# A change to a kernel

A Trainium2 kernel in Tile. Each change is traced through the code before it is run; then its result is given, and at the end why.

## The inputs

From the reference program:

~~~python
D_MODEL = 2048
BATCH = 1
SEQ = 256
DEPTH = 2
MEM_LEN = 256
A_WIDTH = D_MODEL // 2
B_WIDTH = D_MODEL - A_WIDTH
DIFF_HEAD_DIM = 64
DIFF_HEADS = B_WIDTH // (2 * DIFF_HEAD_DIM)
CONF_KERNEL = 31
SHORT_KERNEL = 3
C_WIDTH = D_MODEL
X_HEADS = 4
X_HEAD_DIM = D_MODEL // X_HEADS
D_FF = 4 * D_MODEL
Q_BLOCK = 128
EPS = 1e-6
N_EVEN = (DEPTH + 1) // 2
N_ODD = DEPTH // 2
EVEN_IN = 2 * A_WIDTH + 3 * B_WIDTH
ODD_IN = 3 * C_WIDTH
kernel_name = "hybrid_conformer_diffattn_shortconv_trunk"
_drawn_inputs = setup_inputs
def setup_inputs(seed: int = 0) -> dict:
    key = jax.random.key(seed)
    ks = iter(jax.random.split(key, 32))
    f32 = jnp.float32
    def dense(shape):
        return jax.random.normal(next(ks), shape, f32) * (shape[-2] ** -0.5)
    def gain(shape):
        return 1.0 + 0.02 * jax.random.normal(next(ks), shape, f32)
    def small(shape, scale=0.02):
        return scale * jax.random.normal(next(ks), shape, f32)
    return {
        "x": jax.random.normal(next(ks), (BATCH, SEQ, D_MODEL), f32),
        "mem": jax.random.normal(next(ks), (BATCH, MEM_LEN, D_MODEL), f32),
        "mem_norm_g": gain((D_MODEL,)),
        "final_norm_g": gain((D_MODEL,)),
        "mix_norm_g": gain((DEPTH, D_MODEL)),
        "xattn_norm_g": gain((DEPTH, D_MODEL)),
        "mlp_norm_g": gain((DEPTH, D_MODEL)),
        "even_w_in": dense((N_EVEN, D_MODEL, EVEN_IN)),
        "conv_a_w": jax.random.normal(next(ks), (N_EVEN, CONF_KERNEL, A_WIDTH), f32) * (CONF_KERNEL ** -0.5),
        "conv_a_b": small((N_EVEN, A_WIDTH)),
        "ln_a_g": gain((N_EVEN, A_WIDTH)),
        "ln_a_b": small((N_EVEN, A_WIDTH)),
        "lambda_q1": small((N_EVEN, DIFF_HEAD_DIM), 0.1),
        "lambda_k1": small((N_EVEN, DIFF_HEAD_DIM), 0.1),
        "lambda_q2": small((N_EVEN, DIFF_HEAD_DIM), 0.1),
        "lambda_k2": small((N_EVEN, DIFF_HEAD_DIM), 0.1),
        "subln_g": gain((N_EVEN, 2 * DIFF_HEAD_DIM)),
        "even_w_out": dense((N_EVEN, D_MODEL, D_MODEL)),
        "odd_w_in": dense((N_ODD, D_MODEL, ODD_IN)),
        "conv_c_w": jax.random.normal(next(ks), (N_ODD, SHORT_KERNEL, C_WIDTH), f32) * (SHORT_KERNEL ** -0.5),
        "odd_w_out": dense((N_ODD, C_WIDTH, D_MODEL)),
        "xq_w": dense((DEPTH, D_MODEL, D_MODEL)),
        "xk_w": dense((DEPTH, D_MODEL, D_MODEL)),
        "xv_w": dense((DEPTH, D_MODEL, D_MODEL)),
        "xo_w": dense((DEPTH, D_MODEL, D_MODEL)),
        "mlp_w1": dense((DEPTH, D_MODEL, D_FF)),
        "mlp_w2": dense((DEPTH, D_FF, D_MODEL)),
    }
def setup_inputs(seed=0):
    import zlib
    import numpy as np
    out = dict(_drawn_inputs(seed))
    spreads = {}
    factors = {'mem_norm_g': 8.0,
     'final_norm_g': 8.64,
     'xattn_norm_g': 8.0,
     'ln_a_g': 5.048,
     'ln_a_b': 5.844,
     'lambda_q2': 8.0,
     'subln_g': 4.264,
     'mlp_norm_g': 3.345}
    for name, (base, spread) in spreads.items():
        noise = np.random.default_rng([zlib.crc32(name.encode()), seed]).standard_normal(out[name].shape)
        drawn = base * np.exp(spread * noise) if base else spread * noise
        out[name] = __import__('jax').numpy.asarray(drawn.astype(out[name].dtype))
    for name, factor in factors.items():
        out[name] = (out[name] * factor).astype(out[name].dtype)
    return out
~~~

## The kernel

This version passes the check below. Parts that the changes do not touch are left out, as marked.

~~~python
from contextlib import ExitStack
import numpy as np
import concourse.bass as bass
import concourse.tile as tile
from concourse import mybir
from concourse.masks import make_identity
from concourse._compat import with_exitstack
F32 = mybir.dt.float32
F32R = mybir.dt.float32r
I32 = mybir.dt.int32
AF = mybir.ActivationFunctionType
ALU = mybir.AluOpType
AX = mybir.AxisListType
P = 128
D = 2048
S = 256
NC = D // P
AW = 1024
NA = AW // P
H1 = 8
XH = 4
EPS = 1e-6
LAM0 = 0.2
NEG = -3.0e38
CK = 31
VEC = {}
# ... lines 27 to 34 left out
NV = _n
NG = VEC["conv_a_b"]
@with_exitstack
def trunk(ctx: ExitStack, tc: tile.TileContext, d):
    nc = tc.nc
    T, G = nc.tensor, nc.gpsimd
    inorder = [False]
    class Engine:
        def __init__(self, engine, token):
            self.engine, self.token = engine, token
        def __getattr__(self, name):
            def call(*a, **k):
                i = getattr(self.engine, name)(*a, **k)
                if inorder[0]:
                    tc.stamp_issue_order_token(i.ins, self.token)
                return i
            return call
    V, A = Engine(nc.vector, "dve"), Engine(nc.scalar, "act")
    head = ctx.enter_context(tc.tile_pool(name="head", bufs=1))
    xpool = ctx.enter_context(tc.tile_pool(name="xpool", bufs=1))
    half = ctx.enter_context(tc.tile_pool(name="half", bufs=13))
    wraw = ctx.enter_context(tc.tile_pool(name="wraw", bufs=4))
    wspl = ctx.enter_context(tc.tile_pool(name="wspl", bufs=3))
    tmp = ctx.enter_context(tc.tile_pool(name="tmp", bufs=2))
    const = ctx.enter_context(tc.tile_pool(name="const", bufs=1))
    small = ctx.enter_context(tc.tile_pool(name="small", bufs=4))
    gvec = head.tile([P, NG], F32, name="gvec")
    mrbc = head.tile([P, S], F32, name="mrbc")
    head.tile([P, 480 - NG - S], F32, name="rest")
    brow = small.tile([P, 2], F32, name="brow", bufs=1)
    small.tile([P, 88], F32, name="even", bufs=1)
    pools = {}
    BUFS = {"att": {"t32": 7, "rb": 3, "sq": 2}, "mlp": {"t32": 2, "rb": 1}}
    def scratch(tag, name, shape=(P, S)):
        return pools[pools["now"]].tile(list(shape), F32, tag=tag, name=name, bufs=BUFS[pools["now"]][tag])
    ps_mm = ctx.enter_context(tc.tile_pool(name="ps_mm", bufs=4, space=bass.MemoryType.PSUM))
    ps_at = ctx.enter_context(tc.tile_pool(name="ps_at", bufs=3, space=bass.MemoryType.PSUM))
    ps_nm = ctx.enter_context(tc.tile_pool(name="ps_nm", bufs=1, space=bass.MemoryType.PSUM))
    def f(ap):
        return ap.bitcast(F32)
    x = xpool.tile([P, NC, S], F32, name="x")
    nc.sync.dma_start(out=gvec, in_=d["vec"][:, :NG])
    vec = const.tile([P, NV - NG], F32, name="vec")
    ident = const.tile([P, P], F32, name="ident")
    make_identity(nc, ident)
    onec = {}
    for n in (2048, 1024, 128):
        onec[n] = const.tile([P, 1], F32, name=f"onec{n}")
        G.memset(onec[n], 1.0 / n)
    idle = half.tile([P, 512], F32R, tag="half", name="idle")
    V.memset(f(idle), 0.0)
    rest = ps_nm.tile([P, 512], F32, tag="nm", name="rest")
    for _ in range(11):
        T.matmul(rest, idle[:, :P], idle, start=True, stop=True)
    zero = small.tile([P, 1], F32, name="zero", bufs=1)
    V.memset(zero, 0.0)
    A.copy(zero, zero)
    def col(name, c=0):
        i = VEC[name] + c
        return gvec[:, i:i + 1] if i < NG else vec[:, i - NG:i - NG + 1]
    neglam = const.tile([P, 1], F32, name="neglam")
    subg = const.tile([P, 1], F32, name="subg")
    def load_vec():
        nc.sync.dma_start(out=vec, in_=d["vec"][:, NG:])
        lv = vec[:, VEC["lam"] - NG:VEC["lam"] - NG + 256].rearrange("p (a b) -> p a b", a=4)
        lp = scratch("t32", "lp")[:, :128].rearrange("p (a b) -> p a b", a=2)
        V.tensor_tensor(lp, lv[:, 0:4:2], lv[:, 1:4:2], op=ALU.mult)
        ls = small.tile([P, 2], F32, name="ls", bufs=1)
        V.reduce_sum(out=ls, in_=lp, axis=AX.X)
        le = small.tile([P, 2], F32, name="le", bufs=1)
        A.activation(le, ls, AF.Exp)
        V.tensor_tensor(neglam, le[:, 1:2], le[:, 0:1], op=ALU.subtract)
        V.tensor_scalar(neglam, neglam, -LAM0, None, op0=ALU.add)
        V.tensor_scalar(subg, col("subln_g"), 1.0 - LAM0, None, op0=ALU.mult)
    GRP = 2
# ... lines 110 to 112 left out
    END = 1 << 30
    background, stages = [], []
    rate, calls, strict = [0], [0], [False]
    def ordered(i, token):
        tc.stamp_issue_order_token(i.ins, token)
    def later(fn, lag=4):
        background.append((calls[0] + lag, fn))
    def stage(delay, fn):
        stages.append((calls[0] + delay, fn))
    def run_later(n, upto):
        while n and background and background[0][0] <= upto:
            background.pop(0)[1]()
            n -= 1
    def run_stages(upto):
        while True:
            due = [e for e in stages if e[0] <= upto]
            if not due:
                return
            stages.remove(due[0])
            due[0][1]()
    def mm(*a, **k):
        i = T.matmul(*a, **k)
        if strict[0]:
            ordered(i, "pe")
    def transpose(**k):
        i = T.transpose(**k)
        if strict[0]:
            ordered(i, "pe")
    def weights(src):
# ... lines 142 to 144 left out
        raw = wraw.tile([P, 1024], F32, tag="raw", name="raw")
        hi = wspl.tile([P, 1024], F32R, tag="whi", name="whi")
        lo = wspl.tile([P, 1024], F32R, tag="wlo", name="wlo", bufs=4)
# ... lines 148 to 153 left out
        return hi, lo
    def wide_piece(ps, hi, lo, act, k, first, last):
        w = [slice(j * P, (j + 1) * P) for j in range(8)]
        for j in range(7 if last else 8):
            mm(ps, hi[:, w[j]], act.both(k + j), start=first and j == 0, stop=False)
        for j in range(8):
            mm(ps[:, :S], lo[:, w[j]], act.hi(k + j), start=False, stop=False)
        if last:
            mm(ps, hi[:, w[7]], act.both(k + 7), start=False, stop=True)
    def proj_group(srcs, act, order=(0, 1)):
        pp = [ps_mm.tile([P, 512], F32, tag="mm", name="mm") for _ in srcs]
        for g in order:
            if g == order[-1] and len(srcs) > 1:
                run_stages(END)
            for src, ps in zip(srcs, pp):
                hi, lo = weights(src[:, g * 1024:(g + 1) * 1024])
                first, last = g == order[0], g == order[-1]
                wide_piece(ps, hi, lo, act, g * 8, first, last)
        return pp
    def long_run(ps, h, l, act):
        w = [slice(j * P, (j + 1) * P) for j in range(8)]
        for k in range(15):
            mm(ps, h[k // 8][:, w[k % 8]], act.both(k), start=k == 0, stop=False)
        for k in range(16):
            mm(ps[:, :S], l[k // 8][:, w[k % 8]], act.hi(k), start=False, stop=False)
        mm(ps, h[1][:, w[7]], act.both(15), start=False, stop=True)
        return ps
    def proj_long(src, act):
        ps = ps_mm.tile([P, 512], F32, tag="mm", name="mm")
        h, l = zip(*[weights(src[:, g * 1024:(g + 1) * 1024]) for g in range(2)])
        return long_run(ps, h, l, act)
    def proj(src, act):
        return proj_group([src], act)[0]
    def summed(ps):
        t = tmp32("sum")
        A.copy(t, ps[:, S:])
        V.tensor_tensor(t, ps[:, :S], t, op=ALU.add)
        return t
    def proj_rows(src, xh, xl, before=None):
        pp = [ps_mm.tile([P, 512], F32, tag="mm", name="mmr") for _ in range(2)]
# ... lines 194 to 205 left out
    class Act:
        def __init__(self, nch, name):
            self.t = [half.tile([P, 4, 2, S], F32R, tag="half", name=name) for _ in range(nch // 4)]
        def hi(self, k):
            return self.t[k // 4][:, k % 4, 0]
        def lo(self, k):
            return self.t[k // 4][:, k % 4, 1]
        def both(self, k):
            return self.t[k // 4][:, k % 4].rearrange("p a s -> p (a s)")
        def put(self, k, src):
            A.copy(self.hi(k), src)
            V.tensor_tensor(self.lo(k), src, f(self.hi(k)), op=ALU.subtract)
        def put2(self, k, src):
            t, src = self.t[k // 4][:, k % 4:k % 4 + 2], src.rearrange("p (a s) -> p a s", a=2)
            A.copy(t[:, :, 0], src)
            V.tensor_tensor(t[:, :, 1], src, f(t[:, :, 0]), op=ALU.subtract)
        def put_scaled(self, k, src, g):
            A.activation(self.hi(k), src, AF.Copy, scale=g)
            V.scalar_tensor_tensor(self.lo(k), src, g, f(self.hi(k)), op0=ALU.mult, op1=ALU.subtract)
    def joined(*acts):
        a = Act(0, "")
        a.t = [t for b in acts for t in b.t]
        return a
    def mean_rows(acc, n, pool=None, tag="nm"):
        ps = (pool or ps_nm).tile([P, 512], F32, tag=tag, name="nmr")
        for t in range(2):
            mm(ps[:, t:t + 1], acc[:, t * P:(t + 1) * P], onec[n], start=True, stop=True)
        return ps[:, 0:2]
    def spread(rows):
        ps = ps_nm.tile([P, 512], F32, tag="nm", name="nmb")[:, :S]
        for t in range(2):
            transpose(out=ps[:, t * P:(t + 1) * P], in_=rows[:, t:t + 1].broadcast_to([P, P]), identity=ident)
        return ps
    def rstd_rows(acc, n, pool=None, name="rrow", rows=None, late=None):
        v = small.tile([P, 2], F32, tag="rs_v", name="rs_v")
        V.tensor_scalar(v, mean_rows(acc, n), EPS, None, op0=ALU.add)
        if rows is not None:
            V.scalar_tensor_tensor(v, rows, 1.0 / n, v, op0=ALU.mult, op1=ALU.add)
        if late is not None:
            V.tensor_tensor(v, mean_rows(late, n, ps_mm, "mm"), v, op=ALU.add)
        return rsqrt(v, 2, pool, name)
    def rsqrt(v, w, pool=None, name="rrow"):
        y = (pool or small).tile([P, w], F32, tag=f"{name}{w}", name=name, bufs=4 if w == 2 and not pool else 1)
        V.tensor_scalar(y.bitcast(I32), v.bitcast(I32), -0.5, float(0x5F3759DF), op0=ALU.mult, op1=ALU.add)
        V.tensor_scalar(v, v, -0.5, None, op0=ALU.mult)
        t = small.tile([P, w], F32, tag=f"rs_t{w}", name="rs_t", bufs=2 if w == 2 else 1)
        for _ in range(3):
            V.tensor_tensor(t, y, y, op=ALU.mult)
            V.tensor_tensor(t, t, v, op=ALU.mult)
            V.scalar_tensor_tensor(y, t, 1.5, y, op0=ALU.add, op1=ALU.mult)
        return y
    def to_sbuf(ps, pool=None, name="rb"):
        r = pool.tile([P, S], F32, tag=name, name=name) if pool else scratch("rb", name)
        A.copy(r, ps)
        return r
    def rstd(acc, n, rows=None):
        return to_sbuf(spread(rstd_rows(acc, n, rows=rows)))
    class SumSq:
        def __init__(self):
            self.acc = tmp.tile([P, S], F32, tag="accsq", name="accsq")
            self.first, self.rows = True, None
        def add(self, src):
            if self.first:
                A.activation(self.acc, src, AF.Square)
                self.first = False
                return
            sq = scratch("sq" if pools["now"] == "att" else "t32", "sq")
            A.activation(sq, src, AF.Square)
            V.tensor_tensor(self.acc, self.acc, sq, op=ALU.add)
    def tmp32(name="t32"):
        return scratch("t32", name)
    def residual(k, ps, nxt, ss, gname):
        for i in range(2):
            V.tensor_tensor(x[:, k], x[:, k], ps[:, i * S:(i + 1) * S], op=ALU.add)
        if nxt is not None:
            nxt.put_scaled(k, x[:, k], col(gname, k))
        if ss is not None:
            ss.add(x[:, k])
        if gname == "final_norm_g" and ss is not None:
            A.activation(x[:, k], x[:, k], AF.Copy, scale=col(gname, k))
    def softmax_rows(src, width, scale):
        mx = small.tile([P, 1], F32, tag="mx", name="mx")
        V.reduce_max(out=mx, in_=src, axis=AX.X)
        nm = small.tile([P, 1], F32, tag="nmx", name="nmx")
        V.tensor_scalar(nm, mx, -scale, None, op0=ALU.mult)
        return softmax_from(src, nm, width, scale)
    def softmax_from(src, bias, width, scale):
        p = pools["att"].tile([P, S], F32, tag="pexp", name="pexp", bufs=4)
        sm = small.tile([P, 1], F32, tag="psum", name="psum")
        A.activation(p[:, :width], src, AF.Exp, bias=bias, scale=scale, accum_out=sm)
        inv = small.tile([P, 1], F32, tag="pinv", name="pinv")
        V.reciprocal(inv, sm)
        return p, inv
    mem_r = {}
    def even_mixer():
        xa, ss = Act(NC, "xn"), SumSq()
        w = d["even_in"]
        mask = pools["att"].tile([P, 2, P], F32, name="mask", bufs=1)
        G.memset(mask, 0.0)
        G.affine_select(out=mask[:, 1], in_=mask[:, 1], compare_op=ALU.is_ge, fill=-NEG, base=0,
                        pattern=[[-1, P]], channel_multiplier=1)
        def load_x(g):
            nc.sync.dma_start(out=x[:, 2 * g:2 * g + 2], in_=d["xT"][:, 2 * g:2 * g + 2])
            for k in (2 * g, 2 * g + 1):
                xa.put_scaled(k, x[:, k], col("mix0", k))
                stage(4, lambda k=k: ss.add(x[:, k]))
            if g == 7:
                stage(6, x_rows)
        rr = {}
        def x_rows():
            rr["col"] = rstd_rows(ss.acc, D, const, "rcol")
            stage(2, x_spread)
        def x_spread():
            rr["bc"] = to_sbuf(spread(rr["col"]))
        vh = half.tile([P, 2, AW], F32R, tag="half", name="vh")
        vl = half.tile([P, 2, AW], F32R, tag="half", name="vl")
# ... lines 322 to 332 left out
        orig = half.tile([P, H1, S], F32, tag="half", name="orig")
        def qk(c, hl, name, sign):
            t = summed(proj(w[2 * NA + c], xa))
            V.scalar_tensor_tensor(t, t, sign, r, op0=ALU.mult, op1=ALU.mult)
            A.copy(hl[:, 0], t)
            V.tensor_tensor(hl[:, 1], t, f(hl[:, 0]), op=ALU.subtract)
            return hl
        m, mss = Act(NC, "mem"), SumSq()
        ov = small.tile([P, 2 * H1], F32, tag="ov", name="ov", bufs=1)
        def scores(h, q, k):
            pr = {}
            banks = [ps_at.tile([P, 512], F32, tag="at", name="sc") for _ in range(2)]
# ... lines 345 to 353 left out
            for t in range(2):
                wd = (t + 1) * P
                for c in range(2):
                    sc = tmp32("scm")
                    mn = small.tile([P, 1], F32, tag="mx", name="mn")
# ... lines 359 to 370 left out
        def turn(h, pr):
            pt = ps_at.tile([P, 512], F32, tag="at", name="ptd")
            for t in range(2):
                for kt in range(t + 1):
                    o = kt * S + t * P
                    transpose(out=pt[:, o:o + P], in_=pr[t, 0][0][:, kt * P:(kt + 1) * P], identity=ident)
            ahl = pools["att"].tile([P, 2, 512], F32R, tag="pt", name="ahl")
            G.memset(f(ahl[:, :, S:S + P]), 0.0)
            for o, n in ((0, S), (S + P, P)):
                A.copy(ahl[:, 0, o:o + n], pt[:, o:o + n])
                V.tensor_tensor(ahl[:, 1, o:o + n], pt[:, o:o + n], f(ahl[:, 0, o:o + n]), op=ALU.subtract)
            stage(D2, lambda: heads_out(h, ahl))
        def heads_out(h, ahl):
            po = ps_at.tile([P, 512], F32, tag="at", name="po")[:, :S]
            hs = slice(h * P, (h + 1) * P)
            for kt in range(2):
                o = slice(kt * S, (kt + 1) * S)
                mm(po, vh[:, kt, hs], ahl[:, 0, o], start=kt == 0, stop=False)
                mm(po, vl[:, kt, hs], ahl[:, 0, o], start=False, stop=False)
                mm(po, vh[:, kt, hs], ahl[:, 1, o], start=False, stop=kt == 1)
            osq = scratch("sq", "osq")
            A.activation(osq, po, AF.Square)
            A.activation(orig[:, h], po, AF.Copy, scale=subg)
            stage(D3, lambda: head_mean(h, osq))
        def head_mean(h, osq):
            V.tensor_scalar(ov[:, 2 * h:2 * h + 2], mean_rows(osq, P), EPS, None, op0=ALU.add)
            if h == H1 - 1:
                stage(1, heads_norm)
        def heads_norm():
            orow = rsqrt(ov, 2 * H1)
            rr["co"] = Act(H1, "co")
            for h in range(H1):
                stage(3 + 2 * h, lambda h=h: head_norm(h, orow))
        def head_norm(h, orow):
            on = tmp32("on")
            V.tensor_tensor(on, orig[:, h], to_sbuf(spread(orow[:, 2 * h:2 * h + 2])), op=ALU.mult)
            rr["co"].put(h, on)
        def mem_rows():
            mem_r["col"] = rstd_rows(mss.acc, D, const, "mrcol")
            stage(3, mem_spread)
        def mem_spread():
            A.copy(mrbc, spread(mem_r["col"]))
        mem_r["bc"] = mrbc
        def head(h):
            mem_piece(m, mss, h)
            if h == H1 - 1:
                stage(4, mem_rows)
            qkt = pools["att"].tile([P, 2, 2, S], F32R, tag="pt", name="dqk")
            q, k = qk(h, qkt[:, 0], "dq", -0.125), qk(H1 + h, qkt[:, 1], "dk", 1.0)
            stage(D0, lambda h=h, q=q, k=k: scores(h, q, k))
        a = half.tile([P, NA, S], F32, tag="half", name="a")
        cv = half.tile([P, NA, S], F32, tag="half", name="cv")
        lsum = pools["att"].tile([P, S], F32, tag="lsum", name="lsum", bufs=1)
# ... lines 424 to 431 left out
            def tap(c=c, i=i, j=CK - 1):
                s = CK - 1 - j
                if not s:
                    ordered(V.tensor_scalar(cv[:, c], a[:, c], col("conv_a_w", i + j), col("conv_a_b", c),
                                            op0=ALU.mult, op1=ALU.add), "lo")
                else:
                    ordered(V.scalar_tensor_tensor(cv[:, c, s:], a[:, c, :S - s], col("conv_a_w", i + j),
                                                   cv[:, c, s:], op0=ALU.mult, op1=ALU.add), "lo")
            def total(c=c):
                if c == 0:
                    V.tensor_copy(lsum, cv[:, 0])
                else:
                    V.tensor_tensor(lsum, lsum, cv[:, c], op=ALU.add)
# ... lines 445 to 456 left out
        def ln_mean():
            rows = small.tile([P, 2], F32, tag="mu", name="mu", bufs=1)
            V.tensor_copy(rows, mean_rows(lsum, AW))
            stage(1, lambda: ln_spread(rows))
        def ln_spread(rows):
            ln["mu"] = to_sbuf(spread(rows))
            ln["ss"] = SumSq()
            for c in range(NA):
                later(lambda c=c: ln_center(c), 1)
            later(ln_rows, 1)
        def ln_center(c):
            V.tensor_tensor(cv[:, c], cv[:, c], ln["mu"], op=ALU.subtract)
            ln["ss"].add(cv[:, c])
        def ln_rows():
            stage(1, ln_rstd)
        def ln_rstd():
            rows = rstd_rows(ln["ss"].acc, AW)
            stage(3, lambda: ln_rspread(rows))
        def ln_rspread(rows):
            ln["r"] = to_sbuf(spread(rows))
            ln["cat"] = Act(NA, "ca")
            for c in range(NA):
                later(lambda c=c: ln_out(c), 1)
        def ln_out(c):
            y = tmp32("lny")
            V.scalar_tensor_tensor(y, cv[:, c], col("ln_a_g", c), ln["r"], op0=ALU.mult, op1=ALU.mult)
            sg = tmp32("lns")
            A.activation(sg, y, AF.Sigmoid, bias=col("ln_a_b", c))
            V.scalar_tensor_tensor(y, y, col("ln_a_b", c), sg, op0=ALU.add, op1=ALU.mult)
            ln["cat"].put(c, y)
# ... lines 487 to 493 left out
        nxt, nss = Act(NC, "xn"), SumSq()
        cat = joined(cat_a, cat_o)
        for c, ps in enumerate(proj_group([d["even_out"][c] for c in range(3)], cat, (1, 0))):
# ... lines 497 to 499 left out
        return nxt, nss, kmem
    def odd_mixer(xa, ss):
        w = d["odd_in"]
        y, m = Act(NC, "y"), Act(NC, "mem")
# ... lines 504 to 525 left out
        nxt, nss = Act(NC, "xn"), SumSq()
# ... lines 527 to 529 left out
    def mem_piece(m, ss, g):
        raw = wraw.tile([P, 1024], F32, tag="raw", name="memraw")
        nc.sync.dma_start(out=raw[:, :512], in_=d["memT"][:, g * 512:(g + 1) * 512])
        for j in range(2):
            k = g * 2 + j
            src = raw[:, j * S:(j + 1) * S]
            m.put_scaled(k, src, col("mem_norm_g", k))
            if ss is not None:
                ss.add(src)
    def cross_keys(l, m):
        keys = [half.tile([P, 2, 4, S], F32, tag="half", name="keys") for _ in range(2)]
        for c in range(NC):
            V.tensor_tensor(keys[c // 8][:, c // 4 % 2, c % 4], summed((proj_long if l else proj)(d[f"xk{l}"][c], m)), mem_r["bc"],
                            op=ALU.mult)
        vals = [half.tile([P, 2, 2, 512], F32, tag="half", name="vals") for _ in range(2)]
        for h in range(XH):
            for t, ps in enumerate(proj_rows(d[f"xv{l}"][h], m.hi, m.lo)):
                A.activation(vals[h // 2][:, h % 2, t], ps, AF.Copy, scale=mem_r["col"][:, t:t + 1])
        return keys, vals
    def split(src, shape):
        hl = half.tile([P, 2] + shape, F32R, tag="half", name="hl")
        A.copy(hl[:, 0], src)
        V.tensor_tensor(hl[:, 1], src, f(hl[:, 0]), op=ALU.subtract)
        return hl
    def cross(l, xa, ss, kmem):
# ... lines 555 to 558 left out
        def scores(h, q, k):
            v = split(vals[h // 2][:, h % 2], [2, 512])
            pr = []
            for t in range(2):
                tq = slice(t * P, (t + 1) * P)
                ps = ps_at.tile([P, 512], F32, tag="at", name="sx")[:, :S]
# ... lines 565 to 572 left out
        def turn(h, pr, v):
            pt = ps_at.tile([P, 512], F32, tag="at", name="ptx")
            for t in range(2):
                for kt in range(2):
                    transpose(out=pt[:, kt * S + t * P:kt * S + (t + 1) * P], in_=pr[t][:, kt * P:(kt + 1) * P],
                              identity=ident)
            pb = pools["att"].tile([P, 2, 512], F32R, tag="pt", name="pb")
            A.copy(pb[:, 0], pt)
            V.tensor_tensor(pb[:, 1], pt, f(pb[:, 0]), op=ALU.subtract)
            stage(X2, lambda: heads_out(h, pb, v))
        def heads_out(h, pb, v):
            if h % 2 == 0:
                oa.t += Act(8, "o").t
            for i in range(4):
                if i % 2 == 0:
                    bank = ps_at.tile([P, 512], F32, tag="at", name="pox")
# ... lines 589 to 597 left out
        for h in range(XH):
            q = half.tile([P, 2, 4, S], F32R, tag="half", name="xq")
# ... lines 600 to 610 left out
        nxt, nss = Act(NC, "xn"), SumSq()
        for c, ps in enumerate(proj_group([d[f"xo{l}"][c] for c in range(4)], oa)):
# ... lines 613 to 617 left out
    SEVENS = (0, 1,)
    NS = 8
    class Chunk:
        def __init__(self, src):
            self.src, self.h, self.l = src, [None, None], [None, None]
        def load(self):
            self.raw = [wraw.tile([P, 1024], F32, tag="raw", name="raw") for _ in range(2)]
            for g, raw in enumerate(self.raw):
                ordered(nc.sync.dma_start(out=raw, in_=self.src[:, g * 1024:(g + 1) * 1024]), "load")
        def hi(self, g):
            self.h[g] = wspl.tile([P, 1024], F32R, tag="whi", name="whi")
            A.copy(self.h[g], self.raw[g])
        def lo(self, g):
            self.l[g] = wspl.tile([P, 1024], F32R, tag="wlo", name="wlo", bufs=4)
            V.tensor_tensor(self.l[g], self.raw[g], f(self.h[g]), op=ALU.subtract)
        def lo_added(self, g, pool=None):
            if pool:
                self.l[g] = pool.tile([P, 1024], F32R, tag="half", name="wlo")
            else:
                self.l[g] = wspl.tile([P, 1024], F32R, tag="wlo", name="wlo", bufs=4)
            A.activation(self.l[g], self.raw[g], AF.Copy, scale=-1.0)
            G.dma_start(out=self.l[g], in_=self.raw[g], accum_op=ALU.add)
        def run(self, act, pool, tag):
            self.ps = long_run(pool.tile([P, 512], F32, tag=tag, name="mm"), self.h, self.l, act)
    class Step:
        def __init__(self, src, first):
            self.src, self.first = src, first
        def load(self):
            self.raw = [pools["mlp"].tile([P, 4, 2, P], F32, tag="raws", name="raws", bufs=4) for _ in range(2)]
            for i, t in enumerate(self.raw):
                ordered(nc.sync.dma_start(out=t.rearrange("p c k f -> p c (k f)"),
                                          in_=self.src[4 * i:4 * i + 4].rearrange("c p f -> p c f")), "load")
            self.b1, self.b2 = [t.rearrange("p c k f -> p k c f") for t in self.raw]
        def s_hi(self):
            if self.first:
                s = half.tile([P, 2, 2, 4, P], F32R, tag="half", name="sw")
                self.sh, self.sl = s[:, 0], s[:, 1]
            else:
                self.sh = wspl.tile([P, 2, 4, P], F32R, tag="whi", name="shi")
                self.sl = wspl.tile([P, 2, 4, P], F32R, tag="wlo", name="slo", bufs=4)
            A.copy(self.sh, self.b1)
        def s_lo(self):
            V.tensor_tensor(self.sl, self.b1, f(self.sh), op=ALU.subtract)
        def t1(self):
            V.tensor_tensor(self.b1[:, 0], self.b2[:, 0], self.b1[:, 0], op=ALU.subtract)
        def b_hi(self):
            self.bt = pools["mlp"].tile([P, 2, 4, P], F32R, tag="b22", name="b22", bufs=1)
            A.copy(self.bt[:, 0], self.b2[:, 1])
        def b_lo(self):
            V.tensor_tensor(self.bt[:, 1], self.b2[:, 1], f(self.bt[:, 0]), op=ALU.subtract)
        def t3(self):
            V.tensor_tensor(self.b2[:, 0], self.b2[:, 1], self.b2[:, 0], op=ALU.subtract)
        def t2(self):
            V.tensor_tensor(self.b2[:, 1], self.b2[:, 1], self.b1[:, 0], op=ALU.subtract)
        def t4(self):
            V.tensor_tensor(self.b1[:, 1], self.b2[:, 1], self.b1[:, 1], op=ALU.subtract)
        def t32_hi(self):
            self.tt = pools["mlp"].tile([P, 2, 2, 4, P], F32R, name="tw", bufs=1)
            A.copy(self.tt[:, 0], self.b2)
        def t32_lo(self):
            V.tensor_tensor(self.tt[:, 1], self.b2, f(self.tt[:, 0]), op=ALU.subtract)
        def t14_hi(self):
            self.to = half.tile([P, 2, 2, 4, P], F32R, tag="half", name="tw")
            A.copy(self.to[:, 0], self.b1)
        def t14_lo(self):
            V.tensor_tensor(self.to[:, 1], self.b1, f(self.to[:, 0]), op=ALU.subtract)
        def run(self, pp, act, sa, s):
            single = [[[q(k)[:, t * P:(t + 1) * P] for q in (act.hi, act.lo)] for t in range(2)]
                      for k in (2 * s, 2 * s + 1)]
            comb = [[sa[s // 2][:, s % 2, n, i] for i in range(2)] for n in range(4)]
            w = {"b11": (self.sh[:, 0], self.sl[:, 0]), "b21": (self.sh[:, 1], self.sl[:, 1]),
                 "b22": (self.bt[:, 0], self.bt[:, 1]), "t1": (self.to[:, 0, 0], self.to[:, 1, 0]),
                 "t4": (self.to[:, 0, 1], self.to[:, 1, 1]), "t3": (self.tt[:, 0, 0], self.tt[:, 1, 0]),
                 "t2": (self.tt[:, 0, 1], self.tt[:, 1, 1])}
            for i, a, b in ((1, single[0][0], "b11"), (2, single[1][0], "b21"), (5, comb[3], "t1"),
                            (4, single[1][1], "t4"), (3, comb[2], "b22"), (6, comb[0], "t2"), (7, comb[1], "t3")):
                h, l = [q.rearrange("p c f -> p (c f)") for q in w[b]]
                mm(pp[i], a[0], h, start=s == 0, stop=False)
                mm(pp[i], a[1], h, start=False, stop=False)
                mm(pp[i], a[0], l, start=False, stop=s == 7)
    class Sevens:
        def __init__(self, acc):
            self.pp = {i: (ps_mm if i < 5 else ps_at).tile([P, 512], F32, tag="mm" if i < 5 else "at", name=f"p{i}")
                       for i in range(1, 8)}
            (c11, c12), (c21, c22) = [[acc[:, i, j * 512:(j + 1) * 512] for j in range(2)] for i in range(2)]
            p, add, sub = self.pp, ALU.add, ALU.subtract
            self.todo = [(c11, 0, add), (c11, p[2], add), (c12, p[5], add), (c12, p[3], add), (c22, p[5], add),
                         (c21, p[4], sub), (0, p[6], add), (c12, 0, add), (0, p[7], add), (c21, 0, add),
                         (c22, 0, add)]
        def start(self):
            self.u = pools["mlp"].tile([P, 1024], F32, tag="u", name="u", bufs=1)[:, :512]
            A.copy(self.u, self.pp[1])
        def sums(self, n):
            for _ in range(min(n, len(self.todo))):
                out, other, op = [self.u if type(q) is int else q for q in self.todo.pop(0)]
                V.tensor_tensor(out, out, other, op=op)
    def turned(rows, nxt=None, g=None):
        chan = x[:, :NS]
        toks = chan.rearrange("p k s -> p (k s)").rearrange("p (t c) -> p t c", t=2)
        banks = [ps_at.tile([P, 512], F32, tag="at", name="xt") for _ in range(3)]
        if g and nxt is None:
            banks.append(ps_mm.tile([P, 512], F32, tag="mm", name="xtm"))
        else:
            banks.append(ps_nm.tile([P, 512], F32, tag="nm", name="xtn"))
        for i, bank in enumerate(banks):
            for j in range(4):
                if rows:
                    src = chan[:, i % 2 * 4 + j, i // 2 * P:(i // 2 + 1) * P]
                else:
                    k = 2 * i + j // 2
                    src = toks[:, j % 2, k * P:(k + 1) * P]
                transpose(out=bank[:, j * P:(j + 1) * P], in_=src, identity=ident)
        for i, bank in enumerate(banks):
            pair = range(2 * i, 2 * i + 2)
            if g and nxt is None:
                for k in pair:
                    A.activation(x[:, k], bank[:, k % 2 * S:(k % 2 + 1) * S], AF.Copy, scale=col(g, k))
                continue
            A.copy(chan[:, 2 * i:2 * i + 2].rearrange("p k s -> p (k s)"), bank)
            for k in pair if nxt else ():
                nxt.put_scaled(k, x[:, k], col(g, k))
        return toks
    def mlp(l, xa, ss, gname):
        w1, w2 = d[f"w1{l}"], d[f"w2{l}"]
        firsts = [[Chunk(w1[qd * NC + c]) for c in range(NC)] for qd in range(4)]
        ns = 4 if l in SEVENS else 3
        seconds = [[Chunk(w2[c][:, qd * D:(qd + 1) * D]) for c in range(NS if qd < ns else 0, NC)] for qd in range(4)]
        steps = [[Step(w2[:NS, :, o:o + 2 * P], o % D == 0) for o in range(qd * D, (qd + 1) * D, 2 * P)]
                 for qd in range(ns)]
        loads = []
# ... lines 748 to 753 left out
        turn = [0]
        row = {}
        nxt = nss = sevens = acc = None
        def fetch(kind):
            if turn[0] + 2 < len(loads):
                for q in loads[turn[0] + 2]:
                    if isinstance(q, kind):
                        q.load()
        def first_out(ps, v, c, between=lambda: None):
            u = tmp32("sum")
            A.copy(u, ps[:, S:])
            between()
            V.tensor_tensor(u, ps[:, :S], u, op=ALU.add)
            V.scalar_tensor_tensor(u, u, 0.0, row["r"], op0=ALU.max, op1=ALU.mult)
            return lambda: A.activation(v[:, c % 4 // 2, c % 2 * 2:c % 2 * 2 + 2].rearrange("p h f -> p (h f)"), u,
                                        AF.Square)
        def hid_hi(hid, v):
            t = half.tile([P, 4, 2, S], F32R, tag="half", name="hid")
            hid.t.append(t)
            A.copy(t[:, :, 0], v.rearrange("p a (o h) f -> p (a o) (h f)", o=2))
        def hid_lo(hid, v):
            t = hid.t[-1]
            V.tensor_tensor(t[:, :, 1], v.rearrange("p a (o h) f -> p (a o) (h f)", o=2), f(t[:, :, 0]),
                            op=ALU.subtract)
        def combine(u, n):
            a11, a21, a12, a22 = [u[:, :, i] for i in range(4)]
            out, a, b, op = ((a22, a21, a22, ALU.add), (a21, a11, a21, ALU.subtract), (a11, a22, a11, ALU.subtract),
                             (a12, a12, a11, ALU.subtract))[n]
            V.tensor_tensor(out, a, b, op=op)
        def comb_hi(sa, u):
            t = half.tile([P, 2, 4, 2, P], F32R, tag="half", name="hs")
            sa.append(t)
            A.copy(t[:, :, :, 0], u)
        def comb_lo(sa, u):
            V.tensor_tensor(sa[-1][:, :, :, 1], u, f(sa[-1][:, :, :, 0]), op=ALU.subtract)
        def second_out(k, ps):
            for i in range(2):
                V.tensor_tensor(x[:, k], x[:, k], ps[:, i * S:(i + 1) * S], op=ALU.add)
# ... lines 792 to 797 left out
        for qd in range(4):
# ... lines 799 to 802 left out
            def units(c):
                if c % 4 == 0:
                    vs[c // 4] = pools["mlp"].tile([P, 2, 4, P], F32, tag="u" if seven and c == 12 else "raws",
                                                   name="uu", bufs=1 if seven and c == 12 else 4)
                return vs[c // 4]
            for c in range(NC):
# ... lines 809 to 857 left out
                if c == NC - 1 and seven:
                    st[1].s_hi()
                    st[1].s_lo()
                if sevens and c < 2:
                    sevens.sums(4 if c == 0 else 11)
                    if c == 1:
                        sevens = None
                if c == 3 and (qd == 0 or not seven):
                    acc = turned(qd == 0)
            if seven:
                first_out(chunks[15].ps, units(15), 15)()
                sevens = Sevens(acc)
                hid_hi(hid, vs[3])
                hid_lo(hid, vs[3])
                if closing:
                    nxt, nss = Act(NC, "xn") if l == 0 else None, SumSq()
                for k in range(8):
                    st[k].run(sevens.pp, hid, sa, k)
                    fetch(Step)
                    w = outs[k]
                    w.hi(1)
                    if closing and k == 7:
                        sevens.start()
                    if k and closing:
                        residual(NS + k - 1, outs[k - 1].ps, nxt, nss if l else None, gname)
                        if w.l[0] is None:
                            w.lo(0)
                    elif k:
                        second_out(NS + k - 1, outs[k - 1].ps)
                        w.lo(0)
                    w.run(hid, ps_nm, "nm")
                    fetch(Chunk)
                    turn[0] += 1
                    if k < 7:
                        s = st[k + 1]
# ... lines 893 to 914 left out
                    elif closing:
                        sevens.sums(11)
                        nss.rows = brow
                        for t in range(2):
                            A.activation(pools["mlp"].tile([P, 1024], F32, tag="raws", name="junk", bufs=4), acc[:, t],
                                         AF.Square, accum_out=nss.rows[:, t:t + 1])
                        late = SumSq() if l else None
                        nss.late = late and late.acc
                        residual(NC - 1, w.ps, nxt, late, gname)
                        turned(False, nxt, gname)
                        if l == 0:
                            pairs = [x[:, k:k + 2].rearrange("p a s -> p (a s)") for k in range(NS, NC, 2)]
                            sq = [pools["mlp"].tile([P, 1024], F32, tag="raws", name="sq2", bufs=4)[:, :512]
                                  for _ in range(2)]
                            for i, q in enumerate(pairs):
                                A.activation(sq[min(i, 1)], q, AF.Square)
                                if i:
# ... lines 932 to 964 left out
    def scoped(name, fn, *a):
        pools["now"] = name
        with tc.tile_pool(name=name, bufs=4) as pools[name]:
            return fn(*a)
    def attentions(first):
        a = even_mixer() if first else odd_mixer(*state)
        return cross(0 if first else 1, *a)
    def last(*a):
        _, ss = mlp(1, *a)
        r = spread(rstd_rows(ss.acc, D, rows=ss.rows, late=ss.late))
        for n, k in enumerate((8, 9, 10, 12, 14, 0, 2, 4, 6)):
            w = 1 if n < 2 else 2
            o = slice(k, k + w)
            V.tensor_tensor(x[:, o], x[:, o], r.rearrange("p (a s) -> p a s", a=1).broadcast_to([P, w, S]), op=ALU.mult)
            (nc.scalar if n % 2 else nc.sync).dma_start(out=d["yT"][:, o], in_=x[:, o])
    state = scoped("att", attentions, True)
    state = scoped("mlp", mlp, 0, *state, "mix1")
    state = scoped("att", attentions, False)
    scoped("mlp", last, *state, "final_norm_g")
def _cols(v):
    v = np.atleast_2d(v)
    n, c = v.shape
    return v.reshape(n, c // P, P).transpose(2, 1, 0).reshape(P, -1)
def _blocks(w, n):
    k, c = w.shape
    return np.ascontiguousarray(w.reshape(k // P, P, c // n, n).transpose(2, 1, 0, 3)).reshape(c // n, P, -1)
def _acts(a):
    return np.ascontiguousarray(a.T.reshape(NC, P, S).transpose(1, 0, 2))
def kernel(**inputs):
# ... lines 994 to 1022 left out
    d = {k: nc.dram_tensor(k, a.shape, F32, kind="ExternalInput").ap() for k, a in arrays.items()}
    d["yT"] = nc.dram_tensor("yT", (P, NC, S), F32, kind="ExternalOutput").ap()
# ... lines 1025 to 1030 left out
~~~

## The check

Each version is built for the chip and then run in the instruction-level simulator with its race detector on. The run must end, and the outputs must be finite and agree with the reference within bounds. A version can fail by a data race, a semaphore race, a deadlock, NaN or inf, wrong values, a read of memory that it has not written, or a refusal by the build. The simulator fills memory that was never written with NaN and refuses most reads of bytes that still belong to an earlier tile. Tile gives a tile its slot at its first write; tiles of one tag take their slots in the order in which the code first writes them, while other ready work may be reordered; a deadlock over slots is found when the kernel is built.

## Change 1, to the kernel above

~~~diff
--- before.py
+++ after.py
@@ -62,7 +62,7 @@
     mrbc = head.tile([P, S], F32, name="mrbc")
     head.tile([P, 480 - NG - S], F32, name="rest")
     brow = small.tile([P, 2], F32, name="brow", bufs=1)
-    small.tile([P, 88], F32, name="even", bufs=1)
+    small.tile([P, 64], F32, name="even", bufs=1)
     pools = {}
     BUFS = {"att": {"t32": 7, "rb": 3, "sq": 2}, "mlp": {"t32": 2, "rb": 1}}
     def scratch(tag, name, shape=(P, S)):
@@ -78,9 +78,9 @@
     ident = const.tile([P, P], F32, name="ident")
     make_identity(nc, ident)
     onec = {}
-    for n in (2048, 1024, 128):
-        onec[n] = const.tile([P, 1], F32, name=f"onec{n}")
-        G.memset(onec[n], 1.0 / n)
+    for n in (-2048, -1024, -128, 1024):
+        onec[n] = const.tile([P, 1], F32, name=f"onec{abs(n)}{"p" if n > 0 else ""}")
+        G.memset(onec[n], 1.0 / n if n > 0 else 0.5 / n)
     idle = half.tile([P, 512], F32R, tag="half", name="idle")
     V.memset(f(idle), 0.0)
     rest = ps_nm.tile([P, 512], F32, tag="nm", name="rest")
@@ -238,21 +238,24 @@
         return ps
     def rstd_rows(acc, n, pool=None, name="rrow", rows=None, late=None):
         v = small.tile([P, 2], F32, tag="rs_v", name="rs_v")
-        V.tensor_scalar(v, mean_rows(acc, n), EPS, None, op0=ALU.add)
+        V.tensor_scalar(v, mean_rows(acc, -n), -0.5 * EPS, None, op0=ALU.add)
         if rows is not None:
-            V.scalar_tensor_tensor(v, rows, 1.0 / n, v, op0=ALU.mult, op1=ALU.add)
+            V.scalar_tensor_tensor(v, rows, -0.5 / n, v, op0=ALU.mult, op1=ALU.add)
         if late is not None:
-            V.tensor_tensor(v, mean_rows(late, n, ps_mm, "mm"), v, op=ALU.add)
+            V.tensor_tensor(v, mean_rows(late, -n, ps_mm, "mm"), v, op=ALU.add)
         return rsqrt(v, 2, pool, name)
     def rsqrt(v, w, pool=None, name="rrow"):
         y = (pool or small).tile([P, w], F32, tag=f"{name}{w}", name=name, bufs=4 if w == 2 and not pool else 1)
-        V.tensor_scalar(y.bitcast(I32), v.bitcast(I32), -0.5, float(0x5F3759DF), op0=ALU.mult, op1=ALU.add)
-        V.tensor_scalar(v, v, -0.5, None, op0=ALU.mult)
-        t = small.tile([P, w], F32, tag=f"rs_t{w}", name="rs_t", bufs=2 if w == 2 else 1)
-        for _ in range(3):
-            V.tensor_tensor(t, y, y, op=ALU.mult)
-            V.tensor_tensor(t, t, v, op=ALU.mult)
-            V.scalar_tensor_tensor(y, t, 1.5, y, op0=ALU.add, op1=ALU.mult)
+        V.tensor_scalar(y.bitcast(I32), v.bitcast(I32), -0.5, float(0x5F3759DF - 0x40400000), op0=ALU.mult, op1=ALU.add)
+        t, a = [small.tile([P, w], F32, tag=f"{n}{w}", name=n, bufs=1) for n in ("rs_t", "rs_a")]
+        V.tensor_tensor(t, y, y, op=ALU.mult)
+        V.tensor_tensor(t, t, v, op=ALU.mult)
+        V.tensor_scalar(a, t, 1.5, 2.5, op0=ALU.mult, op1=ALU.add)
+        V.tensor_tensor(t, a, t, op=ALU.mult)
+        V.scalar_tensor_tensor(y, t, 1.875, y, op0=ALU.add, op1=ALU.mult)
+        V.tensor_tensor(t, y, y, op=ALU.mult)
+        V.tensor_tensor(t, t, v, op=ALU.mult)
+        V.scalar_tensor_tensor(y, t, 1.5, y, op0=ALU.add, op1=ALU.mult)
         return y
     def to_sbuf(ps, pool=None, name="rb"):
         r = pool.tile([P, S], F32, tag=name, name=name) if pool else scratch("rb", name)
@@ -274,9 +277,10 @@
             V.tensor_tensor(self.acc, self.acc, sq, op=ALU.add)
     def tmp32(name="t32"):
         return scratch("t32", name)
-    def residual(k, ps, nxt, ss, gname):
+    def residual(k, ps, nxt, ss, gname, between=lambda: None):
         for i in range(2):
             V.tensor_tensor(x[:, k], x[:, k], ps[:, i * S:(i + 1) * S], op=ALU.add)
+        between()
         if nxt is not None:
             nxt.put_scaled(k, x[:, k], col(gname, k))
         if ss is not None:
@@ -393,7 +397,7 @@
             A.activation(orig[:, h], po, AF.Copy, scale=subg)
             stage(D3, lambda: head_mean(h, osq))
         def head_mean(h, osq):
-            V.tensor_scalar(ov[:, 2 * h:2 * h + 2], mean_rows(osq, P), EPS, None, op0=ALU.add)
+            V.tensor_scalar(ov[:, 2 * h:2 * h + 2], mean_rows(osq, -P), -0.5 * EPS, None, op0=ALU.add)
             if h == H1 - 1:
                 stage(1, heads_norm)
         def heads_norm():
@@ -696,7 +700,7 @@
                 mm(pp[i], a[1], h, start=False, stop=False)
                 mm(pp[i], a[0], l, start=False, stop=s == 7)
     class Sevens:
-        def __init__(self, acc):
+        def __init__(self, acc, closing):
             self.pp = {i: (ps_mm if i < 5 else ps_at).tile([P, 512], F32, tag="mm" if i < 5 else "at", name=f"p{i}")
                        for i in range(1, 8)}
             (c11, c12), (c21, c22) = [[acc[:, i, j * 512:(j + 1) * 512] for j in range(2)] for i in range(2)]
@@ -704,6 +708,8 @@
             self.todo = [(c11, 0, add), (c11, p[2], add), (c12, p[5], add), (c12, p[3], add), (c22, p[5], add),
                          (c21, p[4], sub), (0, p[6], add), (c12, 0, add), (0, p[7], add), (c21, 0, add),
                          (c22, 0, add)]
+            if closing:
+                self.todo = [self.todo[n] for n in (1, 2, 4, 5, 3, 0, 6, 7, 8, 9, 10)]
         def start(self):
             self.u = pools["mlp"].tile([P, 1024], F32, tag="u", name="u", bufs=1)[:, :512]
             A.copy(self.u, self.pp[1])
@@ -711,7 +717,7 @@
             for _ in range(min(n, len(self.todo))):
                 out, other, op = [self.u if type(q) is int else q for q in self.todo.pop(0)]
                 V.tensor_tensor(out, out, other, op=op)
-    def turned(rows, nxt=None, g=None):
+    def turned(rows, nxt=None, g=None, held=None):
         chan = x[:, :NS]
         toks = chan.rearrange("p k s -> p (k s)").rearrange("p (t c) -> p t c", t=2)
         banks = [ps_at.tile([P, 512], F32, tag="at", name="xt") for _ in range(3)]
@@ -719,7 +725,7 @@
             banks.append(ps_mm.tile([P, 512], F32, tag="mm", name="xtm"))
         else:
             banks.append(ps_nm.tile([P, 512], F32, tag="nm", name="xtn"))
-        for i, bank in enumerate(banks):
+        def turn(i, bank):
             for j in range(4):
                 if rows:
                     src = chan[:, i % 2 * 4 + j, i // 2 * P:(i // 2 + 1) * P]
@@ -727,15 +733,21 @@
                     k = 2 * i + j // 2
                     src = toks[:, j % 2, k * P:(k + 1) * P]
                 transpose(out=bank[:, j * P:(j + 1) * P], in_=src, identity=ident)
-        for i, bank in enumerate(banks):
+        def out(i, bank):
             pair = range(2 * i, 2 * i + 2)
             if g and nxt is None:
                 for k in pair:
                     A.activation(x[:, k], bank[:, k % 2 * S:(k % 2 + 1) * S], AF.Copy, scale=col(g, k))
-                continue
+                return
             A.copy(chan[:, 2 * i:2 * i + 2].rearrange("p k s -> p (k s)"), bank)
             for k in pair if nxt else ():
                 nxt.put_scaled(k, x[:, k], col(g, k))
+        todo = [lambda i=i, fn=fn: fn(i, banks[i]) for fn in (turn, out) for i in range(4)]
+        if held is not None:
+            held += todo[2:]
+            todo = todo[:2]
+        for fn in todo:
+            fn()
         return toks
     def mlp(l, xa, ss, gname):
         w1, w2 = d[f"w1{l}"], d[f"w2{l}"]
@@ -866,7 +878,7 @@
                     acc = turned(qd == 0)
             if seven:
                 first_out(chunks[15].ps, units(15), 15)()
-                sevens = Sevens(acc)
+                sevens = Sevens(acc, closing)
                 hid_hi(hid, vs[3])
                 hid_lo(hid, vs[3])
                 if closing:
@@ -879,7 +891,8 @@
                     if closing and k == 7:
                         sevens.start()
                     if k and closing:
-                        residual(NS + k - 1, outs[k - 1].ps, nxt, nss if l else None, gname)
+                        residual(NS + k - 1, outs[k - 1].ps, nxt, nss if l else None, gname,
+                                 lambda: sevens.sums(4 if k == 7 else 0))
                         if w.l[0] is None:
                             w.lo(0)
                     elif k:
@@ -921,7 +934,8 @@
                         late = SumSq() if l else None
                         nss.late = late and late.acc
                         residual(NC - 1, w.ps, nxt, late, gname)
-                        turned(False, nxt, gname)
+                        nss.held = [] if l else None
+                        turned(False, nxt, gname, nss.held)
                         if l == 0:
                             pairs = [x[:, k:k + 2].rearrange("p a s -> p (a s)") for k in range(NS, NC, 2)]
                             sq = [pools["mlp"].tile([P, 1024], F32, tag="raws", name="sq2", bufs=4)[:, :512]
@@ -971,7 +985,10 @@
         return cross(0 if first else 1, *a)
     def last(*a):
         _, ss = mlp(1, *a)
-        r = spread(rstd_rows(ss.acc, D, rows=ss.rows, late=ss.late))
+        rows = rstd_rows(ss.acc, D, rows=ss.rows, late=ss.late)
+        for fn in ss.held:
+            fn()
+        r = spread(rows)
         for n, k in enumerate((8, 9, 10, 12, 14, 0, 2, 4, 6)):
             w = 1 if n < 2 else 2
             o = slice(k, k + w)
~~~

### Trace

1. Hunks in order.
 - `even` in `small` goes from 88 to 64 floats.
 - `onec` gets keys -2048, -1024, -128 and 1024, each a [P, 1] tile in `const`.
 - `rstd_rows` uses `mean_rows(acc, -n)`, `-0.5 * EPS`, `-0.5 / n` and `mean_rows(late, -n, ...)`.
 - `rsqrt` has a new magic constant, a third-order step plus one Newton step, tags `rs_t{w}` and `rs_a{w}` with bufs=1.
 - `residual` gets `between`, called after its two adds.
 - `head_mean` uses `-P` and `-0.5 * EPS`.
 - `Sevens` takes `closing` and permutes `todo`.
 - `turned` becomes `turn` and `out` closures with an optional `held` list.
 - `mlp` passes `closing`, calls `sums(4 if k == 7 else 0)` from `residual`, and sets `nss.held`.
 - `last` computes the row statistics, then runs the held work, then `spread(rows)`.

2. Space. With 32-byte padding, `even` frees 352 - 256 = 96 bytes. Old `rs_t2` took 2 x 32 bytes; new `rs_t2` and `rs_a2` take 32 each, no change. `rs_a16` adds 64 bytes. `const` has four `onec` tiles instead of three, adding 32. Net: -96 + 64 + 32 = 0 bytes. The space is level.

3. Does every `mean_rows` key exist, and do the names stay apart? The keys used are -2048 (D), -1024 (`ln_rstd`, AW), -128 (`head_mean`), and positive 1024 in `ln_mean`'s `mean_rows(lsum, AW)`. Names are `onec2048`, `onec1024`, `onec128`, `onec1024p`, all distinct. The nested double quotes in the f-string are legal only in a Python from 3.12 on; the interpreter is not shown, so a small doubt remains. Each tile is filled by `G.memset` right at its creation: for n=-2048, `0.5 / n` = -1/4096; for 1024, 1/1024. All are written before any matmul reads them.

4. Sign and scale of `v`. The matmul gives -0.5 * mean; adding -0.5 * EPS gives -0.5 * (mean + EPS). `rows` is a raw sum of squares, times -0.5/n: same scale. `late` through `-n`: same scale. `ov` comes out likewise, and its printed consumer is `rsqrt(ov, 2 * H1)`. Consistent, so the removed `V.tensor_scalar(v, v, -0.5, ...)` has no missing counterpart.

5. Does the integer seed survive a negative float? With m = mean + EPS, the pattern of -0.5m read as int32 is -2^31 + bits(m) - 0x800000. Times -0.5: 0x40000000 - bits(m)/2 + 0x400000. Adding 0x5F3759DF - 0x40400000 gives 0x5F3759DF - bits(m)/2, the old seed. For m = 1: int of -0.5 is 0xBF000000 = -0x41000000; half negated is 0x20800000; plus 0x1EF759DF gives 0x3F7759DF, about 0.966. The Trainium skill (VectorE) says integer operands are converted and exact only below 2^24; here the magnitude is near 2^30, so rounding is about 64 units in the last place, near 1e-5 relative. That is harmless in a seed with 3.4% error.

6. The iteration. With u = m*y*y, t = -u/2. The third-order formula is y*(15/8 - 10u/8 + 3u²/8), which in t is y*(1.875 + 2.5t + 1.5t²). The code forms `a` = 1.5t + 2.5, then t = a*t, then (t + 1.875)*y. It matches. Error 0.034 becomes 2.5 * 0.034³, about 1e-4. The Newton step then makes 1.5 * 1e-8, about 1.5e-8, under fp32 rounding. The values hold.

7. Can bufs=1 for `rs_t` and `rs_a` deadlock or be read stale? Both are written and last read inside one `rsqrt`, all on VectorE. The next call's first write waits only for earlier VectorE instructions in code order, which need nothing from the later call. The "dve" and "lo" tokens follow that code order too. The comprehension's `n` stays local. Same-engine read-after-write does need a semaphore per the Trainium skill's VectorE page; these are tile accesses, which Tile tracks. No cycle.

8. `todo` when closing. Old indices: 0 (c11,u), 1 (c11,p2), 2 (c12,p5), 3 (c12,p3), 4 (c22,p5), 5 (c21,p4), 6 (u,p6), 7 (c12,u), 8 (u,p7), 9 (c21,u), 10 (c22,u). New order is 1,2,4,5,3,0,6,7,8,9,10, every index once. The suspicion is that `c11 += u` may come after u has taken p6. It is sixth, and (u,p6) is seventh; u still holds p1. Only the association of fp32 additions changes.

9. Early `sums(4)`. For k = 1..6 the lambda gives 0 and pops nothing. At k = 7, `st[k].run(sevens.pp, ...)` has already issued the s==7 matmuls with `stop=s == 7`, and `sevens.start()` has copied p1. The four sums read p2, p5, p5, p4, all after their final matmuls by tracked dependency. They write x[:, :8]; `residual` at k = 7 writes x[:, 14]. Are they blocking something PE needs? The s=7 matmuls stand ahead of `w.lo(0)` and `w.run`, and their weights are not made after this point. No cycle. PE writes p3, p6, p7 in other banks. The later `sevens.sums(11)` takes min(11, 7) = 7, finishing before the `junk` squares read `acc` in code order.

10. `turned` with held None. The comprehension gives turn 0..3 then out 0..3, the old order; `return` replaces `continue` inside a function. `fn=fn` and `i=i` are bound per lambda, and the later loop name `fn` does not disturb them. The local `turn` hides nothing used inside `turned`.

11. `turned` held, l = 1. `nss.held` is one list, and `held +=` extends that same object with turn2, turn3, out0..out3. turn0 and turn1 run at once. Could an `out` overwrite x before a transpose reads it? toks spans all of x[:, :8], so out0 overwriting x[:, 0:2] would be fatal before turn3; the held order puts turn2 and turn3 before out0, and all four banks are written from unaltered x. Lines 932 to 964 are partly left out; whether any reads x[:, :8] there for l = 1 is not visible.

12. PSUM slots. `ps_at` has 3: p5, p6, p7 are finished by the sums, so xt0..xt2 get slots, xt2 at its first write in `last`. `ps_mm` has 4: p1 through p4 are finished. The `late` mean now writes its "mm" tile before banks[3] does; its slot is taken at the write, not at `tile()`, and it is read by VectorE and released. The "nm" slot goes from w.ps (read by `residual`) to the mean, then to `spread(rows)`; the held banks do not use it, since `g and nxt is None` picks `ps_mm`. The `late` mean waits on `late.acc`, made from x[:, 15] by ScalarE, which depends on no held transpose. No cycle.

13. Is everything written before output? `for fn in ss.held` scales x[:, 0..7] by the gain before the VectorE multiply by r and the DMA in code order; x[:, 8..15] was scaled in `residual`. `last` runs inside `scoped("mlp", ...)`, so the pools are open, and `tmp`, `small` and PSUM pools are outer. The l = 0 call gets `held` None and never needs it.

14. Weighing. No fault was found. The riskiest new access is the delayed overwrite of x[:, 0:2] against turn2 and turn3; `for fn in (turn, out) for i in range(4)` closes it. Remaining doubt lies in the f-string's Python version and the unprinted mlp lines. The forecast is a pass.

Verdict before the run: it passes the check (chance of passing: 91 in 100).

### Result

The version passed the check. It also gave the right result on a Trainium2 chip.

## Why change 1 passed

A near version deadlocked:

~~~text
DeadlockException: Deadlock detected!
Tile onec1024_107 (needed by I-108, InstMemset from kernel.py::83) is waiting for a slot of tag 'onec1024' (without tag= or offset=, a tile's tag is its name) of pool 'const' (bufs=1); all of that tag's slots are held by onec1024_103.
Tile whi_4531 (needed by I-4534, InstTensorCopy from kernel.py::47) is waiting for a slot of tag 'whi' (without tag= or offset=, a tile's tag is its name) of pool 'wspl' (bufs=3); all of that tag's slots are held by whi_4445, whi_4469, whi_4497.
[cut]
~~~

From that version to this one (the hunks that bear on the fault; 5 others are left out):

~~~diff
--- before.py
+++ after.py
@@ -80,5 +80,5 @@
     onec = {}
     for n in (-2048, -1024, -128, 1024):
-        onec[n] = const.tile([P, 1], F32, name=f"onec{abs(n)}")
+        onec[n] = const.tile([P, 1], F32, name=f"onec{abs(n)}{"p" if n > 0 else ""}")
         G.memset(onec[n], 1.0 / n if n > 0 else 0.5 / n)
     idle = half.tile([P, 512], F32R, tag="half", name="idle")
@@ -747,10 +743,10 @@
             for k in pair if nxt else ():
                 nxt.put_scaled(k, x[:, k], col(g, k))
-        n = 4 if held is None else 3
-        for fn in (turn, out):
-            for i in range(n):
-                fn(i, banks[i])
+        todo = [lambda i=i, fn=fn: fn(i, banks[i]) for fn in (turn, out) for i in range(4)]
         if held is not None:
-            held += [lambda: turn(3, banks[3]), lambda: out(3, banks[3])]
+            held += todo[2:]
+            todo = todo[:2]
+        for fn in todo:
+            fn()
         return toks
     def mlp(l, xa, ss, gname):
~~~

The version holds most narrowly at the name `f"onec{abs(n)}{"p" if n > 0 else ""}"`. An untagged tile's tag is its name, and `const` gives it one slot. In the near version, `f"onec{abs(n)}"` named both the -1024 and the 1024 tile `onec1024`. The message says so: `InstMemset` I-108 needs onec1024_107, and the slot is held by onec1024_103. The first tile is still read in `ln_rstd` through `mean_rows(acc, -n)`. That comes after `ln_mean` needs the second tile, so the first cannot be released in time. The wait on `whi` is likely a consequence. The rule comes from the message and the code; the build stopped, so no program existed.

The other narrow place is `turned` for l = 1. turn3 reads x[:, 3] and x[:, 7], and out1 writes x[:, 2:4]. `todo` puts all four `turn` calls before any `out`, and `held` keeps that order. The near version ran out0 to out2 first and held `turn(3, banks[3])` back, so turn3 would have read an overwritten x[:, 3]: a second fault, not run, hidden by the deadlock.

The arithmetic is consistent: the seed is again 0x5F3759DF - bits(m)/2, and the sign is carried by `-0.5 * EPS` and `-0.5 / n`.

The trace in hindsight. The forecast was right. Step 3 decided it, since it found the four names distinct; it did not say that a shared name would deadlock.

Step 11 is false in "out0 overwriting x[:, 0:2] would be fatal before turn3". turn3 has k = 6 and 7 and reads x[:, 3] and x[:, 7]; turn2 reads x[:, 2] and x[:, 6]. The dangerous writes are out1, on x[:, 2:4], and out3, on x[:, 6:8]. Step 14 repeats the error in "the delayed overwrite of x[:, 0:2] against turn2 and turn3". The line it cites still closes the real risk.

Recounted and right: the 0-byte net of step 2, the seed 0x3F7759DF, the `todo` order, and 4 then 7 sums. The result settles the f-string doubt of step 3. Step 11 left open the unprinted mlp lines.

To carry over. When tiles are made in a loop in a bufs=1 pool without a tag, compute every name for every key, since two live tiles with one name share a slot. When in-place transposes are deferred, list which slices each one reads and each copy-out writes.
